# A change to a kernel

A Trainium2 kernel in Tile for eight cores. Each change is traced through the code before it is run; then its result is given, and at the end why.

## The inputs

From the reference program:

~~~python
D_MODEL = 1024
BATCH = 1
SEQ = 512
DEPTH = 1
CHUNK = 64
HEAD_DIM = 64
N_FOX_HEADS = D_MODEL // (2 * HEAD_DIM)
N_SB_HEADS = D_MODEL // (2 * HEAD_DIM)
N_HEADS = N_FOX_HEADS + N_SB_HEADS
D_FOX = N_FOX_HEADS * HEAD_DIM
D_SB = N_SB_HEADS * HEAD_DIM
D_MIX = D_FOX + D_SB
QBLOCK = 128
N_EXPERTS = 16
N_GROUPS = 4
EXPERTS_PER_GROUP = N_EXPERTS // N_GROUPS
TOP_K = 2
D_EXPERT = D_MODEL
EXPERT_BLOCK = 128
DEEPNORM_ALPHA = (2 * DEPTH) ** 0.25
DEEPNORM_BETA = (8 * DEPTH) ** -0.25
LN_EPS = 1e-5
RMS_EPS = 1e-6
N_MOD = 6
SPLIT_POINTS = (D_FOX, 2 * D_FOX, 3 * D_FOX, 4 * D_FOX, 4 * D_FOX + N_FOX_HEADS,
                4 * D_FOX + N_FOX_HEADS + D_SB, 4 * D_FOX + N_FOX_HEADS + 2 * D_SB)
N_IN = 4 * D_FOX + N_FOX_HEADS + 3 * D_SB
kernel_name = "hybrid_fox_stickbreak_grouped_moe_deepnorm"
_drawn_inputs = setup_float32
def setup_float32(seed: int = 0) -> dict:
    key = jax.random.key(0)
    ks = jax.random.split(key, 18)
    f32 = jnp.float32
    nrm = lambda k, shape, s: jax.random.normal(k, shape, f32) * s
    col_scale = jnp.concatenate([jnp.ones((2 * D_FOX,), f32), jnp.full((D_FOX,), DEEPNORM_BETA, f32),
                                 jnp.ones((D_FOX + N_FOX_HEADS + 2 * D_SB,), f32),
                                 jnp.full((D_SB,), DEEPNORM_BETA, f32)])
    return {
        "x": nrm(ks[0], (BATCH, SEQ, D_MODEL), 1.0),
        "c": nrm(ks[1], (BATCH, D_MODEL), 1.0),
        "w_mod": nrm(ks[2], (DEPTH, D_MODEL, N_MOD * D_MODEL), 0.5 * D_MODEL ** -0.5),
        "b_mod": nrm(ks[3], (DEPTH, N_MOD * D_MODEL), 0.02),
        "w_in": nrm(ks[4], (DEPTH, D_MODEL, N_IN), D_MODEL ** -0.5) * col_scale,
        "b_forget": jax.random.uniform(ks[5], (DEPTH, N_FOX_HEADS), f32, 1.0, 5.0),
        "out_norm_g": 1.0 + nrm(ks[6], (DEPTH, D_MIX), 0.02),
        "w_out": nrm(ks[7], (DEPTH, D_MIX, D_MODEL), D_MIX ** -0.5 * DEEPNORM_BETA),
        "ln1_g": 1.0 + nrm(ks[8], (DEPTH, D_MODEL), 0.02),
        "ln1_b": nrm(ks[9], (DEPTH, D_MODEL), 0.02),
        "w_router": nrm(ks[10], (D_MODEL, N_EXPERTS), D_MODEL ** -0.5),
        "b_router": nrm(ks[11], (N_EXPERTS,), 0.01),
        "w_gate": nrm(ks[12], (DEPTH, N_EXPERTS, D_MODEL, D_EXPERT), D_MODEL ** -0.5),
        "w_up": nrm(ks[13], (DEPTH, N_EXPERTS, D_MODEL, D_EXPERT), D_MODEL ** -0.5 * DEEPNORM_BETA),
        "w_down": nrm(ks[14], (DEPTH, N_EXPERTS, D_EXPERT, D_MODEL), D_EXPERT ** -0.5 * DEEPNORM_BETA),
        "ln2_g": 1.0 + nrm(ks[15], (DEPTH, D_MODEL), 0.02),
        "ln2_b": nrm(ks[16], (DEPTH, D_MODEL), 0.02),
    }
def setup_float32(seed=0):
    import zlib
    import numpy as np
    out = dict(_drawn_inputs(seed))
    spreads = {}
    factors = {'out_norm_g': 4.424, 'ln2_g': 2.874, 'ln2_b': 2.858}
    for name, (base, spread) in spreads.items():
        noise = np.random.default_rng([zlib.crc32(name.encode()), seed]).standard_normal(out[name].shape)
        drawn = base * np.exp(spread * noise) if base else spread * noise
        out[name] = __import__('jax').numpy.asarray(drawn.astype(out[name].dtype))
    for name, factor in factors.items():
        out[name] = (out[name] * factor).astype(out[name].dtype)
    return out
def setup_inputs():
    return {k: jnp.asarray(v).astype(jnp.bfloat16) for k, v in setup_float32(0).items()}
~~~

## The kernel

This version passes the check below. Parts that the changes do not touch are left out, as marked.

~~~python
from concourse import mybir
import concourse.bass as bass
from concourse.kernels.custom_comms import mesh
bf = mybir.dt.bfloat16
f32 = mybir.dt.float32
f16 = mybir.dt.float16
ACT = mybir.ActivationFunctionType
ALU = mybir.AluOpType
AX = mybir.AxisListType
# ... lines 10 to 32 stand in the diff
        def T(shape, dt, name):
            return (eb0 if name in EARLY0 else eb if name in EARLY else sb).tile(shape, dt, name=name)
        cT = T([128, 8], bf, "cT")
        wm1 = T([128, 8, 256], bf, "wm1")
        wm2 = T([128, 8, 512], bf, "wm2")
# ... lines 38 to 44 stand in the diff
        ong = T([128, 1], bf, "ong")
# ... lines 46 to 87 stand in the diff
        idb = T([128, 128], bf, "idb")
        idh = T([128, 128], f16, "idh")
        mfox = T([128, 128], bf, "mfox")
        msb = T([128, 128], bf, "msb")
        ntri = T([128, 128], bf, "ntri")
        onesf = T([128, 512], f32, "onesf")
        trif = T([128, 512], f32, "trif")
        zb = T([128, 128], bf, "zb")
        nc.vector.memset(onesb[:], 1.0)
        nc.vector.memset(nones[:], -1.0)
        nc.vector.memset(zb[:], 0.0)
        nc.vector.memset(onesf[:], 1.0)
        gp.affine_select(idb[:], onesb[:], pattern=[[1, 128]], compare_op=ALU.is_equal, fill=0.0, base=0, channel_multiplier=-1)
        nc.vector.tensor_copy(idh[:], idb[:])
        gp.affine_select(mfox[:], zb[:], pattern=[[-1, 128]], compare_op=ALU.is_ge, fill=NEG, base=0, channel_multiplier=1)
        gp.affine_select(msb[:], zb[:], pattern=[[1, 128]], compare_op=ALU.is_gt, fill=NEG, base=0, channel_multiplier=-1)
        gp.affine_select(ntri[:], nones[:], pattern=[[-1, 128]], compare_op=ALU.is_ge, fill=0.0, base=0, channel_multiplier=1)
        gp.affine_select(trif[:], onesf[:], pattern=[[1, 512]], compare_op=ALU.is_ge, fill=0.0, base=0, channel_multiplier=-1)
        sc1 = T([128, 8], f32, "sc1")
        cs = T([128, 8], f16, "cs")
        nc.scalar.activation(sc1[:], cT[:], ACT.Exp, scale=-1.0)
        nc.vector.tensor_scalar(sc1[:], sc1[:], 1.0, None, ALU.add)
        nc.vector.reciprocal(sc1[:], sc1[:])
        nc.vector.tensor_tensor(cs[:], cT[:], sc1[:], ALU.mult)
        m1 = T([128, 2], f32, "m1")
        m1all = T([128, 8, 2], f32, "m1all")
        m2 = T([1, 512], f32, "m2")
        m2d = nc.dram_tensor("m2_own", [1, 512], f32)
        m2all = nc.dram_tensor("m2_all", [8, 512], f32)
        uT = T([128, 8, 512], f16, "uT")
        qT = T([128, 512], f16, "qT")
        kT = T([128, 512], f16, "kT")
        vv = T([128, 4, 128], f16, "vv")
        gt = T([128, 4, 64], f32, "gt")
        lf = T([128, 4], f32, "lf")
        with tc.psum_pool(name="ps0", bufs=1) as ps:
            p1 = ps.tile([128, 2], f32, name="p1")
            for j in range(2):
                for k in range(8):
                    nc.tensor.matmul(p1[:, j:j + 1], wm1[:, k, j * 128:(j + 1) * 128], cs[:, k:k + 1], start=(k == 0), stop=False)
                nc.tensor.matmul(p1[:, j:j + 1], bm1[0:1, j * 128:(j + 1) * 128], onesb[0:1, 0:1], start=False, stop=True)
            nc.vector.tensor_copy(m1[:], p1[:])
            mesh.tile_mesh_allgather_device(tc, m1all[:], m1[:], "R p f -> S p R f", replica_groups=G8)
            sha = m1all[:, 0:4, :].rearrange("p r j -> p (r j)")
            sca = T([128, 8], f32, "sca")
            nc.vector.tensor_scalar(sca[:], m1all[:, 4:8, :].rearrange("p r j -> p (r j)"), 1.0, None, ALU.add)
            for k in range(8):
                px = ps.tile([128, 512], bf, name="px", bufs=4)
# ... lines 136 to 144 stand in the diff
            nc.tensor.matmul(p2[:], onesb[0:1, 0:1], bm2[:], start=False, stop=True)
            nc.vector.tensor_copy(m2[:], p2[:])
            nc.sync.dma_start(out=m2d[:], in_=m2[:])
            mesh.tile_mesh_allgather_device(tc, m2all[:], m2d[:], replica_groups=G8)
        with tc.psum_pool(name="ps1", bufs=1) as ps:
            pq = ps.tile([128, 512], f32, name="pq")
            pk = ps.tile([128, 512], f32, name="pk")
            for k in range(8):
                nc.tensor.matmul(pq[:], wqk[:, k, 0:128], uT[:, k, :], start=(k == 0), stop=(k == 7))
            for k in range(8):
                nc.tensor.matmul(pk[:], wqk[:, k, 128:256], uT[:, k, :], start=(k == 0), stop=(k == 7))
            nc.scalar.activation(qT[:], pq[:], ACT.Copy, scale=0.125)
            nc.vector.tensor_copy(kT[:], pk[:])
            fgc = T([128, 4], f32, "fgc")
            for j in range(4):
                pv = ps.tile([128, 193], f32, name="pv", bufs=4)
                for k in range(8):
                    nc.tensor.matmul(pv[:], uT[:, k, j * 128:(j + 1) * 128], wv[:, k, 0:193], start=(k == 0), stop=(k == 7))
                nc.vector.tensor_copy(vv[:, j, :], pv[:, 0:128])
                nc.scalar.activation(gt[:, j, :], pv[:, 128:192], ACT.Exp, scale=-1.0)
                nc.vector.tensor_copy(fgc[:, j:j + 1], pv[:, 192:193])
            nc.vector.tensor_scalar(gt[:], gt[:], 1.0, None, ALU.add)
            nc.vector.reciprocal(gt[:], gt[:])
            h0 = T([128, 4], f32, "h0")
            h1 = T([128, 4], f32, "h1")
            nc.vector.tensor_scalar(h0[:], fgc[:], bfg[:], None, ALU.add)
            nc.vector.tensor_scalar(h1[:], h0[:], -1.0, 40.0, ALU.mult, ALU.min)
            nc.scalar.activation(h1[:], h1[:], ACT.Exp)
# ... lines 173 to 175 left out
        Oa = T([128, 4, 128], f16, "Oa")
        nF = T([1, 512], f32, "nF")
        a2a = T([128, 8, 64], f16, "a2a")
        a2r = T([128, 8, 64], f16, "a2r")
# ... lines 180 to 184 left out
        spT = T([128, 4, 512], f16, "spT")
        wT = T([128, 4, 512], f16, "wT")
        with tc.psum_pool(name="ps2", bufs=1) as ps, tc.sbuf_pool(name="at", bufs=2) as at:
# ... lines 188 to 209 left out
            for i in range(4):
# ... lines 211 to 215 left out
                nm = at.tile([128, 1], f32, name="nm")
                nc.vector.tensor_reduce(nm[:], pl[:, 0:L], AX.X, ALU.max, negate=True)
                P = at.tile([128, 512], f16, name="P")
                nc.scalar.activation(P[:, 0:L], pl[:, 0:L], ACT.Exp, bias=nm[:], accum_out=smf[:, i:i + 1])
                pt = ps.tile([128, 512], f16, name="pt")
                for j in range(i + 1):
                    nc.tensor.transpose(pt[:, j * 128:(j + 1) * 128], P[:, j * 128:(j + 1) * 128], idh[:])
                PT = at.tile([128, 512], f16, name="PT")
                nc.vector.tensor_copy(PT[:, 0:L], pt[:, 0:L])
                po = ps.tile([128, 128], f32, name="po")
                for j in range(i + 1):
                    nc.tensor.matmul(po[:, 0:64], PT[:, j * 128:(j + 1) * 128], vv[:, j, 0:64], start=(j == 0), stop=(j == i))
                for j in range(i + 1):
                    nc.tensor.matmul(po[:, 64:128], wT[:, j, i * 128:(i + 1) * 128], vv[:, j, 64:128], start=(j == 0), stop=(j == i))
                os_ = at.tile([128, 128], f32, name="os_")
                nc.vector.tensor_copy(os_[:], po[:])
                sq = at.tile([128, 64], f32, name="sq")
                nc.scalar.activation(sq[:], os_[:, 0:64], ACT.Square, accum_out=ssf[:, i:i + 1])
                nc.scalar.activation(sq[:], os_[:, 64:128], ACT.Square, accum_out=sss[:, i:i + 1])
                t1 = at.tile([128, 1], f32, name="t1")
                nc.vector.tensor_scalar(t1[:], smf[:, i:i + 1], smf[:, i:i + 1], 64e-6, ALU.mult, ALU.mult)
                nc.vector.tensor_tensor(t1[:], ssf[:, i:i + 1], t1[:], ALU.add)
                nc.scalar.activation(rsf[:, i:i + 1], t1[:], ACT.Ln, scale=1.0 / 64)
                nc.scalar.activation(rsf[:, i:i + 1], rsf[:, i:i + 1], ACT.Exp, scale=-0.5)
                t2 = at.tile([128, 1], f32, name="t2")
                nc.vector.tensor_scalar(t2[:], sss[:, i:i + 1], 64e-6, None, ALU.add)
                nc.scalar.activation(rss[:, i:i + 1], t2[:], ACT.Ln, scale=1.0 / 64)
                nc.scalar.activation(rss[:, i:i + 1], rss[:, i:i + 1], ACT.Exp, scale=-0.5)
                nc.vector.scalar_tensor_tensor(Oa[:, i, 0:64], os_[:, 0:64], rsf[:, i:i + 1], gt[:, i, :], ALU.mult, ALU.mult)
                nc.vector.tensor_scalar(Oa[:, i, 64:128], os_[:, 64:128], rss[:, i:i + 1], None, ALU.mult)
                pot = ps.tile([128, 512], f16, name="pt")
# ... lines 247 to 299 stand in the diff
            nmx = lt.tile([64, 1], f32, name="nmx")
            pr = lt.tile([64, 16], f32, name="pr")
            sm = lt.tile([64, 1], f32, name="sm")
            nc.vector.tensor_reduce(nmx[:], plg[:], AX.X, ALU.max, negate=True)
            nc.scalar.activation(pr[:], plg[:], ACT.Exp, bias=nmx[:], accum_out=sm[:])
            nc.vector.reciprocal(sm[:], sm[:])
            nc.vector.tensor_scalar(pr[:], pr[:], sm[:], None, ALU.mult)
            sel = lt.tile([64, 4, 4], f32, name="sel")
            nc.vector.tensor_tensor(sel[:].rearrange("p a b -> p (a b)"), pr[:], br[:], ALU.add)
            pp = lt.tile([64, 4, 6], f32, name="pp")
            nc.vector.tensor_tensor(pp[:, :, 0:3], sel[:, :, 0:3], sel[:, :, 1:4], ALU.add)
            nc.vector.tensor_tensor(pp[:, :, 3:5], sel[:, :, 0:2], sel[:, :, 2:4], ALU.add)
            nc.vector.tensor_tensor(pp[:, :, 5:6], sel[:, :, 0:1], sel[:, :, 3:4], ALU.add)
            gs = lt.tile([64, 4], f32, name="gs")
            nc.vector.tensor_reduce(gs[:], pp[:], AX.X, ALU.max)
            gm = lt.tile([64, 1], f32, name="gm")
            nc.vector.tensor_reduce(gm[:], gs[:], AX.X, ALU.max)
            eq = lt.tile([64, 4], f32, name="eq")
            nc.vector.tensor_scalar(eq[:], gs[:], gm[:], None, ALU.is_equal)
# ... lines 319 to 328 stand in the diff
            sf = selm[:].rearrange("p a b -> p (a b)")
            nc.vector.max(mx[:], sf)
            nc.vector.tensor_copy(mx[:, 2:4], mx[:, 4:6])
            rp = lt.tile([64, 16], f32, name="rp")
# ... lines 333 to 399 stand in the diff
~~~

## The check

Each version is built for the chip and then run in the instruction-level simulator with its race detector on. The run must end, and the outputs must be finite and agree with the reference within bounds. A version can fail by a data race, a semaphore race, a deadlock, NaN or inf, wrong values, a read of memory that it has not written, or a refusal by the build. The simulator fills memory that was never written with NaN and refuses most reads of bytes that still belong to an earlier tile. Tile gives a tile its slot at its first write; tiles of one tag take their slots in the order in which the code first writes them, while other ready work may be reordered; a deadlock over slots is found when the kernel is built. The race detector takes semaphore waits and drains, with what follows from them, as order. Queue order serves between TensorE's matmuls and transposes, except in the row-tile case below; on another engine it does not order a compute instruction's write after an earlier compute instruction's read, whatever the distance. It also counts as data races, when nothing orders them, two engines on one PSUM bank and 32-partition quadrant, reads included; two matmuls from different row tiles of one tiling mode into one bank and quadrant; and two Pool instructions in which different Q7 cores both read or both write the same 16 partitions, the cores being counted from each operand's start partition. A wait on an engine's compute instruction covers its earlier compute instructions. Most reads of SBUF or PSUM bytes last written under another tensor's name are refused, padding included.

## Change 1, to the kernel above

~~~diff
--- before.py
+++ after.py
@@ -10,23 +10,27 @@
 G8 = [list(range(8))]
 ALPHA = 2.0 ** 0.25
 NEG = -1.0e30
+DEPTH = 4
+i32 = mybir.dt.int32
+u32 = mybir.dt.uint32
+SYNC = mybir.DependencyInfo(mybir.DependencyClass.Sync, mybir.DependencyReason.DATA)
 def input_shard_spec():
+    c8 = ("core_a", "core_b", "hbm")
     return {
-        "w_gate": (None, None, None, ("core_b", "hbm")),
-        "w_up": (None, None, None, ("core_b", "hbm")),
-        "w_down": (None, None, ("core_b", "hbm"), None),
+        "w_gate": (None, None, None, c8),
+        "w_up": (None, None, None, c8),
+        "w_down": (None, None, c8, None),
     }
 def kernel(tc, ins, outs):
     nc = tc.nc
     ds = bass.ds
     pid = nc.partition_id()
-    half = pid // 4
     I = {k: ins[k] for k in ins}
     with tc.sbuf_pool(name="sb", bufs=1) as sb:
         early = tc.sbuf_pool(name="early", bufs=1)
         eb = early.__enter__()
         EARLY = {"cT", "wm1", "wm2", "bm1", "bm2", "xs", "wqk", "wv", "bfg", "uT", "qT", "kT", "vv", "gt", "lf", "m1", "m1all", "m2",
-                 "fgc", "h0", "h1", "sca", "Oa", "nF", "spT", "wT", "trif", "mfox", "msb", "ntri", "nones", "zb", "a2a", "onesf"}
+                 "fgc", "h0", "h1", "sca", "Oa", "nF", "spT", "wT", "trif", "mfox", "msb", "ntri", "nones", "zb", "a2a", "a2r", "onesf", "wo", "xo", "u2own"}
         EARLY0 = {"cT", "wm1", "wm2", "bm1", "bm2", "xs", "wqk", "wv", "uT", "m2", "h0", "h1"}
         early0 = tc.sbuf_pool(name="early0", bufs=1)
         eb0 = early0.__enter__()
@@ -38,7 +42,7 @@
         bm1 = T([1, 256], bf, "bm1")
         bm2 = T([1, 512], bf, "bm2")
         xs = T([128, 4, 1024], bf, "xs")
-        xo = T([64, 1024], bf, "xo")
+        xo = T([128, 512], bf, "xo")
         wqk = T([128, 8, 256], bf, "wqk")
         wv = T([128, 8, 200], bf, "wv")
         bfg = T([128, 1], bf, "bfg")
@@ -46,42 +50,54 @@
         wo = T([128, 8, 1024], bf, "wo")
         wr = T([128, 8, 16], bf, "wr")
         br = T([64, 16], bf, "br")
-        lnb = T([64, 4, 1024], bf, "lnb")
-        wgu = T([128, 8, 8, 2, 256], bf, "wgu")
-        wd = T([128, 8, 2, 1024], bf, "wd")
+        lnb = T([128, 2, 512], bf, "lnb")
+        lnc = T([128, 2, 8], bf, "lnc")
+        wg = T([128, 16, 8, 128], bf, "wg")
+        wu = T([128, 16, 8, 128], bf, "wu")
+        wd = T([128, 16, 1024], bf, "wd")
+        nc.scalar.preload_act_table_set("natural_log_exp_and_others")
         q = nc.sync
+        q2 = nc.scalar
+        wmod = I["w_mod"][0]
         q.dma_start(out=cT[:], in_=I["c"][0].rearrange("(p k) -> p k", k=8))
-        wmod = I["w_mod"][0]
         q.dma_start(out=wm1[:], in_=wmod[:, ds(pid * 256, 256)].rearrange("(p k) n -> p k n", k=8))
-        q.dma_start(out=bm1[:], in_=I["b_mod"][:, ds(pid * 256, 256)])
-        q.dma_start(out=xs[:], in_=I["x"][0].rearrange("(j p) d -> p j d", p=128))
+        q2.dma_start(out=bm1[:], in_=I["b_mod"][:, ds(pid * 256, 256)])
+        q2.dma_start(out=xs[:, 0:2], in_=I["x"][0, 0:256].rearrange("(j p) d -> p j d", p=128))
+        q.dma_start(out=xs[:, 2:4], in_=I["x"][0, 256:512].rearrange("(j p) d -> p j d", p=128))
         win = I["w_in"][0].rearrange("(k p) n -> p k n", p=128)
         q.dma_start(out=wqk[:, :, 0:64], in_=win[:, :, ds(pid * 64, 64)])
         q.dma_start(out=wqk[:, :, 64:128], in_=win[:, :, ds(pid * 64 + 2056, 64)])
         q.dma_start(out=wqk[:, :, 128:192], in_=win[:, :, ds(pid * 64 + 512, 64)])
         q.dma_start(out=wqk[:, :, 192:256], in_=win[:, :, ds(pid * 64 + 2568, 64)])
-        q.dma_start(out=wv[:, :, 0:64], in_=win[:, :, ds(pid * 64 + 1024, 64)])
-        q.dma_start(out=wv[:, :, 64:128], in_=win[:, :, ds(pid * 64 + 3080, 64)])
-        q.dma_start(out=wv[:, :, 128:192], in_=win[:, :, ds(pid * 64 + 1536, 64)])
-        q.dma_start(out=wv[:, :, 192:193], in_=win[:, :, ds(pid + 2048, 1)])
-        q.dma_start(out=bfg[:], in_=I["b_forget"][:, ds(pid, 1)].partition_broadcast(128) if False else I["b_forget"][0:1, ds(pid, 1)].to_broadcast([128, 1]))
-        q.dma_start(out=ong[0:64], in_=I["out_norm_g"][0, ds(pid * 64, 64)].rearrange("(p o) -> p o", o=1))
-        q.dma_start(out=ong[64:128], in_=I["out_norm_g"][0, ds(pid * 64 + 512, 64)].rearrange("(p o) -> p o", o=1))
-        q.dma_start(out=wm2[:], in_=wmod[:, ds(pid * 512 + 2048, 512)].rearrange("(p k) n -> p k n", k=8))
-        q.dma_start(out=bm2[:], in_=I["b_mod"][:, ds(pid * 512 + 2048, 512)])
-        q.dma_start(out=xo[:], in_=I["x"][0, ds(pid * 64, 64), :])
-        q.dma_start(out=wo[0:64], in_=I["w_out"][0, 0:512, :].rearrange("(s p) d -> p s d", p=64))
-        q.dma_start(out=wo[64:128], in_=I["w_out"][0, 512:1024, :].rearrange("(s p) d -> p s d", p=64))
-        q.dma_start(out=wr[:], in_=I["w_router"].rearrange("(k p) e -> p k e", p=128))
-        q.dma_start(out=br[:], in_=I["b_router"].rearrange("(o e) -> o e", o=1).to_broadcast([64, 16]))
-        for n, nm in enumerate(("ln1_g", "ln1_b", "ln2_g", "ln2_b")):
-            q.dma_start(out=lnb[:, n, :], in_=I[nm][0:1, :].to_broadcast([64, 1024]))
+        late = []
+        late.append(q.dma_start(out=wv[:, :, 0:64], in_=win[:, :, ds(pid * 64 + 1024, 64)]))
+        late.append(q.dma_start(out=wv[:, :, 64:128], in_=win[:, :, ds(pid * 64 + 3080, 64)]))
+        late.append(q.dma_start(out=wv[:, :, 128:192], in_=win[:, :, ds(pid * 64 + 1536, 64)]))
+        late.append(q.dma_start(out=wv[:, :, 192:193], in_=win[:, :, ds(pid + 2048, 1)]))
+        late.append(q.dma_start(out=bfg[:], in_=I["b_forget"][0:1, ds(pid, 1)].to_broadcast([128, 1])))
+        late.append(q.dma_start(out=wm2[:], in_=wmod[:, ds(pid * 512 + 2048, 512)].rearrange("(p k) n -> p k n", k=8)))
+        late.append(q.dma_start(out=bm2[:], in_=I["b_mod"][:, ds(pid * 512 + 2048, 512)]))
+        late.append(q.dma_start(out=ong[0:64], in_=I["out_norm_g"][0, ds(pid * 64, 64)].rearrange("(p o) -> p o", o=1)))
+        late.append(q.dma_start(out=ong[64:128], in_=I["out_norm_g"][0, ds(pid * 64 + 512, 64)].rearrange("(p o) -> p o", o=1)))
+        for h in range(2):
+            hs, hf = slice(h * 64, h * 64 + 64), slice(h * 512, h * 512 + 512)
+            late.append(q.dma_start(out=xo[hs], in_=I["x"][0, ds(pid * 64, 64), hf]))
+            late.append(q.dma_start(out=wo[hs, :, 0:512], in_=I["w_out"][0, hf, 0:512].rearrange("(s p) d -> p s d", p=64)))
+            late.append(q.dma_start(out=wo[hs, :, 512:1024], in_=I["w_out"][0, hf, 512:1024].rearrange("(s p) d -> p s d", p=64)))
+            for n, nm in enumerate(("ln1_g", "ln1_b")):
+                late.append(q.dma_start(out=lnb[hs, n, :], in_=I[nm][0:1, hf].to_broadcast([64, 512])))
+        late.append(q.dma_start(out=wr[:], in_=I["w_router"].rearrange("(k p) e -> p k e", p=128)))
+        late.append(q.dma_start(out=br[:], in_=I["b_router"].rearrange("(o e) -> o e", o=1).to_broadcast([64, 16])))
+        for n, nm in enumerate(("ln2_g", "ln2_b")):
+            late.append(q.dma_start(out=lnc[:, n, :], in_=I[nm][0].rearrange("(k p) -> p k", p=128)))
         for g in range(4):
-            for e in range(2):
-                ex = half * 2 + (4 * g + e)
-                q.dma_start(out=wgu[:, 2 * g + e, :, 0, :], in_=I["w_gate"][0, ds(ex, 1), :, :].rearrange("o (k p) n -> p (o k) n", p=128))
-                q.dma_start(out=wgu[:, 2 * g + e, :, 1, :], in_=I["w_up"][0, ds(ex, 1), :, :].rearrange("o (k p) n -> p (o k) n", p=128))
-                q.dma_start(out=wd[:, 2 * g + e, :, :], in_=I["w_down"][0, ds(ex, 1), :, :].rearrange("o (h p) n -> p (o h) n", p=128))
+            for e in range(4 * g, 4 * g + 4, 2):
+                for t, nm in ((wg, "w_gate"), (wu, "w_up")):
+                    late.append(q.dma_start(out=t[:, e:e + 2], in_=I[nm][0, e:e + 2].rearrange("e (p k) n -> p e k n", k=8)))
+            for e in range(4 * g, 4 * g + 4, 2):
+                late.append(q.dma_start(out=wd[:, e:e + 2], in_=I["w_down"][0, e:e + 2].rearrange("e p n -> p e n")))
+        for n in range(DEPTH, len(late)):
+            tc.add_manual_dep(late[n].ins, late[n - DEPTH].ins.name, SYNC, reason="pace")
         gp = nc.gpsimd
         onesb = T([128, 128], bf, "onesb")
         nones = T([128, 128], bf, "nones")
@@ -136,9 +152,12 @@
                 for j in range(4):
                     nc.tensor.transpose(px[:, j * 128:(j + 1) * 128], xs[:, j, k * 128:(k + 1) * 128], idb[:])
                 if k % 2 == 0:
-                    nc.vector.tensor_scalar(uT[:, k, :], px[:], sca[:, k:k + 1], m1all[:, k // 2, k % 2:k % 2 + 1], ALU.mult, ALU.add)
+                    ev = nc.vector.tensor_scalar(uT[:, k, :], px[:], sca[:, k:k + 1], m1all[:, k // 2, k % 2:k % 2 + 1], ALU.mult, ALU.add)
                 else:
                     nc.scalar.activation(uT[:, k, :], px[:], ACT.Identity, bias=m1all[:, k // 2, k % 2:k % 2 + 1], scale=sca[:, k:k + 1])
+                if k == 0:
+                    for n in range(DEPTH):
+                        tc.add_manual_dep(late[n].ins, ev.ins.name, SYNC, reason="pace")
             p2 = ps.tile([1, 512], f32, name="p2")
             for k in range(8):
                 nc.tensor.matmul(p2[:], cs[:, k:k + 1], wm2[:, k, :], start=(k == 0), stop=False)
@@ -247,53 +266,106 @@
                 nc.tensor.transpose(pot[:, 0:128], Oa[:, i, :], idh[:])
                 nc.vector.tensor_scalar(a2a[:, 2 * i:2 * i + 2, :].rearrange("p a b -> p (a b)"), pot[:, 0:128], ong[:], None, ALU.mult)
         mesh.tile_mesh_alltoall_device(tc, a2r[:], a2a[:], replica_groups=G8)
-        early.__exit__(None, None, None)
-        x1 = T([64, 1024], f16, "x1")
+        mesh.tile_mesh_alltoall_device(tc, a2r[:], a2a[:], replica_groups=G8)
+        lb = sb
+        x1 = eb.tile([128, 512], f16, name="x1")
         u2own = T([128, 8, 64], f16, "u2own")
-        u2all = T([128, 8, 8, 64], f16, "u2all")
-        Gown = T([64, 16], f32, "Gown")
-        Gall = T([64, 8, 16], f32, "Gall")
-        gfb = T([64, 1024], f32, "gfb")
-        stp = T([64, 2, 6], f32, "stp")
-        mv = T([64, 2], f32, "mv")
-        rstd = T([64, 1], f32, "rstd")
-        nmr = T([64, 1], f32, "nmr")
-        eps = T([128, 1], f32, "eps")
+        gown = eb.tile([64, 32], f32, name="gown")
+        gall = lb.tile([128, 4, 32], f32, name="gall")
+        nc.vector.memset(gown[:, 20:32], 0.0)
+        x1all = lb.tile([128, 4, 1024], f16, name="x1all")
+        eps = eb.tile([128, 1], f32, name="eps")
+        eps2 = lb.tile([128, 1], f32, name="eps2")
         nc.vector.memset(eps[:], 1e-5)
+        nc.vector.memset(eps2[:], 1e-5 / ALPHA ** 2)
+        stri = lb.tile([128, 128], f16, name="stri")
+        ones1 = lb.tile([128, 128], f16, name="ones1")
+        iot = lb.tile([128, 512], f16, name="iot")
+        toki = lb.tile([128, 4], i32, name="toki")
+        tokr = lb.tile([128, 4], i32, name="tokr")
+        tok = lb.tile([128, 4], f16, name="tok")
+        esel = lb.tile([4, 4, 128], f16, name="esel")
+        ones4 = lb.tile([4, 4, 128], f16, name="ones4")
+        bmf = eb.tile([128, 128], f32, name="bmf")
+        idf = eb.tile([128, 128], f32, name="idf")
+        onek = lb.tile([128, 128], bf, name="onek")
+        zer = lb.tile([128, 16], f32, name="zer")
+        nc.vector.memset(ones1[:], 1.0)
+        nc.vector.memset(ones4[:], 1.0)
+        nc.vector.memset(onek[:], 1.0 / 1024)
+        nc.vector.memset(zer[:], 0.0)
+        gp.affine_select(stri[:], ones1[:], pattern=[[-1, 128]], compare_op=ALU.is_ge, fill=0.0, base=0, channel_multiplier=1)
+        nc.vector.tensor_scalar(stri[:], stri[:], -1.0, None, ALU.mult)
+        gp.iota(iot[:], pattern=[[1, 512]], base=0, channel_multiplier=0, allow_small_or_imprecise_dtypes=True)
+        gp.iota(toki[:], pattern=[[16, 4]], base=0, channel_multiplier=1)
+        gp.iota(tokr[:], pattern=[[0, 4]], base=0, channel_multiplier=1)
+        nc.vector.tensor_scalar(tokr[:], tokr[:], 4, None, ALU.logical_shift_right)
+        nc.vector.tensor_scalar(tokr[:], tokr[:], 48, None, ALU.mult)
+        nc.vector.tensor_tensor(tok[:], toki[:], tokr[:], ALU.add)
+        gp.affine_select(esel[:], ones4[:], pattern=[[1, 4], [0, 128]], compare_op=ALU.is_equal, fill=0.0, base=0, channel_multiplier=-1)
+        nc.vector.tensor_copy(idf[:], idb[:])
+        nc.vector.tensor_tensor(bmf[:, 0:64], idf[:, 0:64], idf[:, 64:128], ALU.add)
+        nc.vector.tensor_scalar(bmf[:, 0:64], bmf[:, 0:64], 0.5, None, ALU.mult)
+        nc.vector.tensor_copy(bmf[:, 64:128], bmf[:, 0:64])
+        gfc = lb.tile([128, 8], f32, name="gfc")
+        shp = lb.tile([128, 8], f32, name="shp")
+        scp = lb.tile([128, 8], f32, name="scp")
+        lncf = lb.tile([128, 2, 8], f32, name="lncf")
+        nc.vector.tensor_copy(lncf[:], lnc[:])
         with tc.psum_pool(name="ps3", bufs=1) as ps, tc.sbuf_pool(name="lt", bufs=1) as lt:
-            gab = lt.tile([64, 1024], f32, name="gab")
-            for n, dst in ((0, gab), (3, gfb)):
-                nc.sync.dma_start(out=dst[:], in_=m2all[2 * n:2 * n + 2, :].rearrange("r f -> (r f)").rearrange("(o f) -> o f", o=1).to_broadcast([64, 1024]))
-                nc.vector.tensor_scalar(dst[:], dst[:], 1.0, None, ALU.add)
+            gab = lt.tile([128, 512], f32, name="gab")
+            for h in range(2):
+                nc.sync.dma_start(out=gab[h * 64:h * 64 + 64], in_=m2all[h:h + 1, :].to_broadcast([64, 512]))
+            nc.vector.tensor_scalar(gab[:], gab[:], 1.0, None, ALU.add)
             shf = lt.tile([128, 8], f32, name="shf")
             scf = lt.tile([128, 8], f32, name="scf")
             nc.sync.dma_start(out=shf[:], in_=m2all[2:4, :].rearrange("r (k p) -> p (r k)", p=128))
             nc.sync.dma_start(out=scf[:], in_=m2all[4:6, :].rearrange("r (k p) -> p (r k)", p=128))
+            nc.sync.dma_start(out=gfc[:], in_=m2all[6:8, :].rearrange("r (k p) -> p (r k)", p=128))
+            nc.sync.dma_start(out=shp[:], in_=m2all[2:4, :].rearrange("r f -> (r f)").rearrange("(p k) -> p k", k=8))
+            nc.sync.dma_start(out=scp[:], in_=m2all[4:6, :].rearrange("r f -> (r f)").rearrange("(p k) -> p k", k=8))
             nc.vector.tensor_scalar(scf[:], scf[:], 1.0, None, ALU.add)
-            r1 = lt.tile([64, 1024], f32, name="r1")
-            for h in range(2):
-                py = ps.tile([64, 512], f32, name="py", bufs=2)
-                for s in range(8):
-                    nc.tensor.matmul(py[:], a2r[:, s, :], wo[:, s, h * 512:(h + 1) * 512], start=(s == 0), stop=(s == 7))
-                sl = slice(h * 512, (h + 1) * 512)
-                nc.vector.tensor_tensor(r1[:, sl], py[:], gab[:, sl], ALU.mult)
-                nc.vector.scalar_tensor_tensor(r1[:, sl], xo[:, sl], ALPHA, r1[:, sl], ALU.mult, ALU.add)
-                nc.vector.bn_stats(stp[:, h, :], r1[:, sl])
-            nc.vector.bn_aggr(mv[:], stp[:].rearrange("p a b -> p (a b)"))
-            nc.scalar.activation(rstd[:], mv[:, 1:2], ACT.Ln, bias=eps[0:64])
+            nc.vector.tensor_scalar(scp[:], scp[:], 1.0, None, ALU.add)
+            nc.vector.tensor_scalar(gfc[:], gfc[:], 1.0, 1.0 / ALPHA, ALU.add, ALU.mult)
+            r1 = lt.tile([128, 512], f32, name="r1")
+            py = ps.tile([128, 512], f32, name="py")
+            for s in range(8):
+                for h in range(2):
+                    nc.tensor.matmul(py[h * 64:h * 64 + 64, :], a2r[:, s, :], wo[:, s, h * 512:(h + 1) * 512], start=(s == 0), stop=(s == 7), skip_group_check=True)
+            stp = lt.tile([128, 6], f32, name="stp")
+            mv = lt.tile([128, 2], f32, name="mv")
+            mv2 = lt.tile([128, 2], f32, name="mv2")
+            rstd = lt.tile([128, 1], f32, name="rstd")
+            nmr = lt.tile([128, 1], f32, name="nmr")
+            nc.vector.tensor_tensor(r1[:], py[:], gab[:], ALU.mult)
+            nc.vector.scalar_tensor_tensor(r1[:], xo[:], ALPHA, r1[:], ALU.mult, ALU.add)
+            nc.vector.bn_stats(stp[:], r1[:])
+            nc.vector.bn_aggr(mv[:], stp[:])
+            nc.vector.scalar_tensor_tensor(mv[:, 1:2], mv[:, 0:1], mv[:, 0:1], mv[:, 1:2], ALU.mult, ALU.add)
+            pmv = ps.tile([128, 2], f32, name="pmv")
+            nc.tensor.matmul(pmv[:], bmf[:], mv[:], start=True, stop=True)
+            nc.vector.tensor_copy(mv2[:], pmv[:])
+            nc.vector.tensor_scalar(nmr[:], mv2[:, 0:1], mv2[:, 0:1], -1.0, ALU.mult, ALU.mult)
+            nc.vector.scalar_tensor_tensor(mv2[:, 1:2], mv2[:, 1:2], 1e-5, nmr[:], ALU.add, ALU.add)
+            nc.scalar.activation(rstd[:], mv2[:, 1:2], ACT.Ln)
             nc.scalar.activation(rstd[:], rstd[:], ACT.Exp, scale=-0.5)
-            nc.vector.scalar_tensor_tensor(nmr[:], mv[:, 0:1], -1.0, rstd[:], ALU.mult, ALU.mult)
-            for h in range(2):
-                sl = slice(h * 512, (h + 1) * 512)
-                nc.scalar.activation(r1[:, sl], r1[:, sl], ACT.Identity, bias=nmr[:], scale=rstd[:])
-                nc.vector.tensor_tensor(r1[:, sl], r1[:, sl], lnb[:, 0, sl], ALU.mult)
-                nc.vector.tensor_tensor(x1[:, sl], r1[:, sl], lnb[:, 1, sl], ALU.add)
-            pxt = ps.tile([128, 8, 64], f16, name="pxt")
-            for k in range(8):
-                nc.tensor.transpose(pxt[:, k, :], x1[:, k * 128:(k + 1) * 128], idh[0:64, 0:64])
-            for k in range(8):
-                nc.vector.tensor_scalar(u2own[:, k, :], pxt[:, k, :], scf[:, k:k + 1], shf[:, k:k + 1], ALU.mult, ALU.add)
-            mesh.tile_mesh_allgather_device(tc, u2all[:], u2own[:], "R p k t -> S p k R t", replica_groups=G8)
+            nc.vector.scalar_tensor_tensor(nmr[:], mv2[:, 0:1], -1.0, rstd[:], ALU.mult, ALU.mult)
+            nc.scalar.activation(r1[:], r1[:], ACT.Identity, bias=nmr[:], scale=rstd[:])
+            nc.vector.tensor_tensor(r1[:], r1[:], lnb[:, 0, :], ALU.mult)
+            nc.vector.tensor_tensor(x1[:], r1[:], lnb[:, 1, :], ALU.add)
+            with tc.collective(replica_groups=G8, shared_outs=[x1all[:]], sems=1) as cc:
+                (recv,) = cc.sems
+                inc = 0
+                for h in range(2):
+                    for j in range(4):
+                        inc += cc.remote_dma_broadcast_einops(x1all[:, j, h * 512:(h + 1) * 512], x1[h * 64 + 16 * j:h * 64 + 16 * j + 16, :], remote_sem=recv, repeat="R p f -> S (R p) f")
+                cc.wait_inc(recv, inc, acquire=[x1all[:]])
+            pxt = ps.tile([128, 2, 4, 64], f16, name="pxt")
+            pxv = pxt[:].rearrange("p h k t -> p k h t")
+            for k in range(4):
+                nc.tensor.transpose(pxv[:, k], x1[:, k * 128:(k + 1) * 128], idh[:])
+            for k in range(8):
+                nc.vector.tensor_scalar(u2own[:, k, :], pxt[:, k // 4, k % 4, :], scf[:, k:k + 1], shf[:, k:k + 1], ALU.mult, ALU.add)
             plg = ps.tile([64, 16], f32, name="plg")
             for k in range(8):
                 nc.tensor.matmul(plg[:], u2own[:, k, :], wr[:, k, :], start=(k == 0), stop=(k == 7))
@@ -319,10 +391,10 @@
             pm = lt.tile([64, 5], f32, name="pm")
             nc.vector.memset(pm[:, 0:1], 0.0)
             nc.vector.tensor_tensor_scan(pm[:, 1:5], eq[:], eq[:], 0.0, ALU.max, ALU.max)
-            Mg = lt.tile([64, 4, 1], f32, name="Mg")
-            nc.vector.tensor_tensor(Mg[:, :, 0], pm[:, 1:5], pm[:, 0:4], ALU.subtract)
+            Mg = gown[:, 16:20].rearrange("p (g o) -> p g o", o=1)
+            nc.vector.tensor_tensor(gown[:, 16:20], pm[:, 1:5], pm[:, 0:4], ALU.subtract)
             pen = lt.tile([64, 4, 1], f32, name="pen")
-            nc.vector.tensor_scalar(pen[:], Mg[:], 1.0, -NEG, ALU.subtract, ALU.mult)
+            nc.vector.tensor_scalar(pen[:], Mg, 1.0, -NEG, ALU.subtract, ALU.mult)
             selm = lt.tile([64, 4, 4], f32, name="selm")
             nc.vector.tensor_tensor(selm[:], sel[:], pen[:].to_broadcast([64, 4, 4]), ALU.add)
             mx = lt.tile([64, 8], f32, name="mx")
@@ -333,67 +405,175 @@
             nc.vector.match_replace(rp[:], mx[:], sf, 3.0e30)
             ch = lt.tile([64, 4, 4], f32, name="ch")
             nc.vector.tensor_tensor(ch[:].rearrange("p a b -> p (a b)"), rp[:], sf, ALU.not_equal)
-            nc.vector.tensor_tensor(ch[:], ch[:], Mg[:].to_broadcast([64, 4, 4]), ALU.mult)
+            nc.vector.tensor_tensor(ch[:], ch[:], Mg.to_broadcast([64, 4, 4]), ALU.mult)
             gw = lt.tile([64, 16], f32, name="gw")
             nc.vector.tensor_tensor(gw[:], ch[:].rearrange("p a b -> p (a b)"), pr[:], ALU.mult)
             nc.vector.tensor_reduce(sm[:], gw[:], AX.X, ALU.add)
             nc.vector.reciprocal(sm[:], sm[:])
-            nc.vector.tensor_scalar(Gown[:], gw[:], sm[:], None, ALU.mult)
-            mesh.tile_mesh_allgather_device(tc, Gall[:], Gown[:], "R p f -> S p R f", replica_groups=G8)
-        Gb = T([128, 4, 16], f32, "Gb")
-        nc.sync.dma_start(out=Gb[0:64], in_=Gall[:, 0:8:2, :])
-        nc.sync.dma_start(out=Gb[64:128], in_=Gall[:, 1:8:2, :])
-        ybuf = nc.dram_tensor("y_part", [512, 1024], bf)
-        yred = nc.dram_tensor("y_red", [64, 1024], bf)
-        with tc.psum_pool(name="ps4", bufs=1) as ps, tc.sbuf_pool(name="mo", bufs=2) as mo:
-            Y = mo.tile([128, 4, 1024], bf, name="Y", bufs=1)
-            for b in range(4):
-                py = [ps.tile([128, 512], f32, name=f"py{h}") for h in range(2)]
-                for g in range(4):
-                    hh = mo.tile([128, 4, 128], bf, name="hh")
-                    for e in range(2):
-                        pg = ps.tile([128, 512], f32, name="pg", bufs=3)
-                        for k in range(8):
-                            nc.tensor.matmul(pg[:], u2all[:, k, 2 * b:2 * b + 2, :].rearrange("p r t -> p (r t)"), wgu[:, 2 * g + e, k, :, :].rearrange("p a n -> p (a n)"), start=(k == 0), stop=(k == 7))
-                        si = mo.tile([128, 256], bf, name="si")
-                        nc.scalar.activation(si[:], pg[:, 0:256], ACT.Silu)
-                        ge = nc.vector.snap(half) if False else half
-                        nc.vector.scalar_tensor_tensor(hh[:, 2 * e:2 * e + 2, :].rearrange("p a n -> p (a n)"), pg[:, 256:512], Gb[:, b, ds(ge * 2 + (4 * g + e), 1)], si[:], ALU.mult, ALU.mult)
-                    ph = ps.tile([128, 512], bf, name="ph", bufs=2)
-                    for m in range(4):
-                        nc.tensor.transpose(ph[:, m * 128:(m + 1) * 128], hh[:, m, :], idb[:])
-                    hT = mo.tile([128, 4, 128], bf, name="hT")
-                    nc.vector.tensor_copy(hT[:].rearrange("p a n -> p (a n)"), ph[:])
-                    for m in range(4):
-                        for h in range(2):
-                            nc.tensor.matmul(py[h][:], hT[:, m, :], wd[:, 2 * g + m // 2, m % 2, h * 512:(h + 1) * 512], start=(g == 0 and m == 0), stop=(g == 3 and m == 3))
-                for h in range(2):
-                    nc.vector.tensor_copy(Y[:, b, h * 512:(h + 1) * 512], py[h][:])
-                nc.sync.dma_start(out=ybuf[b * 128:(b + 1) * 128, :], in_=Y[:, b, :])
-        mesh.tile_mesh_reducescatter_device(tc, yred[:], ybuf[:], "R (S p) f -> S p f", replica_groups=G8)
-        with tc.sbuf_pool(name="fin", bufs=1) as fi:
-            yr = fi.tile([64, 1024], bf, name="yr")
-            nc.sync.dma_start(out=yr[:], in_=yred[:])
-            r2 = fi.tile([64, 1024], f32, name="r2")
-            o2 = fi.tile([64, 1024], bf, name="o2")
-            oall = fi.tile([64, 8, 1024], bf, name="oall")
-            st2 = fi.tile([64, 2, 6], f32, name="st2")
-            mv2 = fi.tile([64, 2], f32, name="mv2")
-            rs2 = fi.tile([64, 1], f32, name="rs2")
-            nm2 = fi.tile([64, 1], f32, name="nm2")
+            nc.vector.tensor_scalar(gown[:, 0:16], gw[:], sm[:], None, ALU.mult)
+            with tc.collective(replica_groups=G8, shared_outs=[gall[:]], sems=1) as cc:
+                (recv,) = cc.sems
+                inc = 0
+                for j in range(4):
+                    inc += cc.remote_dma_broadcast_einops(gall[:, j, :], gown[16 * j:16 * j + 16, :], remote_sem=recv, repeat="R p f -> S (R p) f")
+                cc.wait_inc(recv, inc, acquire=[gall[:]])
+        early.__exit__(None, None, None)
+        with tc.psum_pool(name="ps4", bufs=1) as ps, tc.sbuf_pool(name="mo", bufs=1) as mo:
+            xsT = mo.tile([128, 8, 1024], bf, name="xsT")
+            GB = mo.tile([128, 4, 1024], f16, name="GB")
+            ych = [mo.tile([128, 1024, 4], bf, name=f"y{h}") for h in range(2)]
+            rv = [mo.tile([128, 8, 256], bf, name=f"rv{h}") for h in range(2)]
+            gp.memset(xsT[:, :, 512:1024], 0.0)
+            gp.memset(GB[:, :, 512:1024], 0.0)
+            gp.memset(ych[0][:, 0:512, :], 0.0)
+            gp.memset(ych[1][:, 0:512, :], 0.0)
+            Mh = mo.tile([128, 4, 4], f16, name="Mh")
+            nc.vector.tensor_copy(Mh[:], gall[:, :, 16:20].rearrange("p j g -> p g j"))
+            pc = ps.tile([128, 2, 16], f32, name="mi")
+            nc.tensor.matmul(pc[:, 0, :], ones1[:], Mh[:].rearrange("p g j -> p (g j)"), start=True, stop=True, skip_group_check=True)
+            nc.tensor.matmul(pc[:, 1, :], stri[:], Mh[:].rearrange("p g j -> p (g j)"), start=False, stop=True, skip_group_check=True)
+            incl = mo.tile([128, 16], f32, name="incl")
+            nc.vector.tensor_tensor_scan(incl[:], pc[:, 0, :], zer[:], 0.0, ALU.add, ALU.add)
+            ctl = mo.tile([1, 8], i32, name="ctl")
+            pt_ = mo.tile([128, 4, 4], f32, name="pt_")
+            nc.vector.tensor_tensor(pt_[:].rearrange("p g j -> p (g j)"), pc[:, 1, :], incl[:], ALU.add)
+            nc.vector.tensor_tensor(pt_[:], pt_[:], Mh[:], ALU.mult)
+            pos = mo.tile([128, 4], f32, name="pos")
+            nc.vector.tensor_reduce(pos[:], pt_[:].rearrange("p g j -> p j g"), AX.X, ALU.add)
+            P = mo.tile([128, 4, 512], f16, name="P")
+            for j in range(4):
+                nc.vector.tensor_scalar(P[:, j, :], iot[:], pos[:, j:j + 1], None, ALU.is_equal)
+            ev = incl[0:1, :].rearrange("p (g j) -> p g j", j=4)[:, :, 3]
+            nc.vector.tensor_copy(ctl[:, 4:8], ev)
+            cn = mo.tile([1, 4], f32, name="cn")
+            nc.vector.tensor_copy(cn[:], ev)
+            nc.vector.tensor_tensor(cn[:, 1:4], ev[:, 1:4], ev[:, 0:3], ALU.subtract)
+            nc.vector.tensor_scalar(cn[:], cn[:], 1.0, None, ALU.max)
+            nc.vector.tensor_copy(ctl[:, 0:4], cn[:])
+            for k in range(8):
+                px = ps.tile([128, 512], f32, name=("pg" if k % 2 == 0 else "pu"), bufs=2)
+                for j in range(4):
+                    nc.tensor.matmul(px[:], x1all[:, j, :].rearrange("p (a k) -> p k a", k=8)[:, k, :], P[:, j, :], start=(j == 0), stop=(j == 3))
+                if k % 2 == 0:
+                    nc.vector.tensor_scalar(xsT[:, k, 0:512], px[:], scp[:, k:k + 1], shp[:, k:k + 1], ALU.mult, ALU.add)
+                else:
+                    nc.scalar.activation(xsT[:, k, 0:512], px[:], ACT.Identity, bias=shp[:, k:k + 1], scale=scp[:, k:k + 1])
+            nc.scalar.preload_act_table_set("silu_and_others")
+            g4 = mo.tile([128, 4, 4], f16, name="g4")
+            g4f = mo.tile([128, 4, 4], f32, name="g4f")
+            nc.vector.tensor_reduce(g4f[:], gall[:, :, 0:16].rearrange("p j (g e) -> p j e g", e=4), AX.X, ALU.add)
+            nc.vector.tensor_copy(g4[:], g4f[:])
+            pgs = ps.tile([4, 512], f32, name="mi")
+            for j in range(4):
+                nc.tensor.matmul(pgs[:], g4[:, j, :], P[:, j, :], start=(j == 0), stop=(j == 3))
+            gsT = mo.tile([4, 512], f16, name="gsT")
+            nc.vector.tensor_copy(gsT[:], pgs[:])
+            for e in range(4):
+                pb = ps.tile([128, 512], f32, name="py", bufs=2)
+                nc.tensor.matmul(pb[:], esel[:, e, :], gsT[:], start=True, stop=True)
+                nc.scalar.activation(GB[:, e, 0:512], pb[:], ACT.Copy)
+            nreg = []
+            for g in range(4):
+                n = nc.tensor.value_load(ctl[0:1, g:g + 1], min_val=1, max_val=512)
+                sr = nc.tensor.shape_register(g)
+                nc.tensor.move_shape([sr], [[(1, n), (1, 1), (1, 1), (1, 1)]])
+                nreg.append(sr)
+            sP, sV, sA = [0], [0], [0]
+            for g in range(3):
+                sP.append(nc.gpsimd.value_load(ctl[0:1, 4 + g:5 + g], min_val=0, max_val=512))
+                sV.append(nc.vector.value_load(ctl[0:1, 4 + g:5 + g], min_val=0, max_val=512))
+                sA.append(nc.scalar.value_load(ctl[0:1, 4 + g:5 + g], min_val=0, max_val=512))
+            Pown = mo.tile([128, 4, 64], f16, name="Pown")
+            nc.vector.tensor_copy(Pown[:], P[:, :, ds(pid * 64, 64)])
+            z = ps.tile([128, 2, 64, 4], f32, name="z")
+            idxp = mo.tile([128, 4], u32, name="idxp")
+            Pp = mo.tile([128, 4, 4, 128], f16, name="Pp")
+            def gate_up(g):
+                if g == 0:
+                    src = xsT[:, :, 0:512]
+                else:
+                    xg = mo.tile([128, 8, 512], bf, name="xg", bufs=2)
+                    gp.tensor_copy(xg[:], xsT[:, :, ds(sP[g], 512)])
+                    src = xg[:]
+                sr = nreg[g]
+                hT = mo.tile([128, 4, 512], bf, name="hT", bufs=2)
+                for e in range(4):
+                    pg = ps.tile([128, 512], f32, name="pg", bufs=2)
+                    for k in range(8):
+                        nc.tensor.matmul(pg[:].shape_from_register(sr), wg[:, 4 * g + e, k, :], src[:, k, :].shape_from_register(sr), start=(k == 0), stop=(k == 7))
+                    pu = ps.tile([128, 512], f32, name="pu", bufs=2)
+                    for k in range(8):
+                        nc.tensor.matmul(pu[:].shape_from_register(sr), wu[:, 4 * g + e, k, :], src[:, k, :].shape_from_register(sr), start=(k == 0), stop=(k == 7))
+                    si = mo.tile([128, 512], f32, name="si", bufs=3)
+                    nc.scalar.activation(si[:], pg[:], ACT.Silu)
+                    gp.tensor_tensor(si[:], si[:], GB[:, e, ds(sP[g], 512)], ALU.mult)
+                    nc.vector.tensor_tensor(hT[:, e, :], pu[:], si[:], ALU.mult)
+                return hT
+            def down(g, hT):
+                sr = nreg[g]
+                for c in range(8):
+                    py = ps.tile([128, 512], f32, name="py", bufs=2)
+                    for e in range(4):
+                        nc.tensor.matmul(py[:].shape_from_register(sr), wd[:, 4 * g + e, c * 128:(c + 1) * 128], hT[:, e, :].shape_from_register(sr), start=(e == 0), stop=(e == 3))
+                    if c < 4:
+                        nc.scalar.activation(ych[0][:, ds(sA[g], 512), c], py[:], ACT.Copy, scale=gfc[:, c:c + 1])
+                    else:
+                        nc.vector.tensor_scalar(ych[1][:, ds(sV[g], 512), c - 4], py[:], gfc[:, c:c + 1], None, ALU.mult)
+            hs = gate_up(0)
+            for g in range(4):
+                hn = gate_up(g + 1) if g < 3 else None
+                down(g, hs)
+                hs = hn
+                if g == 0:
+                    for c in range(8):
+                        for j in range(4):
+                            nc.tensor.matmul(z[:, c // 4, :, c % 4], x1all[:, j, c * 128:(c + 1) * 128], Pown[:, j, :], start=(c == 0 and j == 0), stop=False, skip_group_check=True)
+                    for j in range(4):
+                        nc.vector.tensor_copy(Pp[:, j].rearrange("p i (r a) -> p i r a", a=16), P[:, j, :].rearrange("p (r i a) -> p i r a", i=4, a=16))
+                    pix = ps.tile([128, 4], f32, name="mi")
+                    for i in range(4):
+                        for j in range(4):
+                            nc.tensor.matmul(pix[:, i:i + 1], Pp[:, j, i, :], tok[:, j:j + 1], start=(i == 0 and j == 0), stop=(j == 3), skip_group_check=True)
+                    nc.vector.tensor_copy(idxp[:], pix[:])
+            nc.scalar.preload_act_table_set("natural_log_exp_and_others")
             for h in range(2):
-                sl = slice(h * 512, (h + 1) * 512)
-                nc.vector.tensor_tensor(r2[:, sl], yr[:, sl], gfb[:, sl], ALU.mult)
-                nc.vector.scalar_tensor_tensor(r2[:, sl], x1[:, sl], ALPHA, r2[:, sl], ALU.mult, ALU.add)
-                nc.vector.bn_stats(st2[:, h, :], r2[:, sl])
-            nc.vector.bn_aggr(mv2[:], st2[:].rearrange("p a b -> p (a b)"))
-            nc.scalar.activation(rs2[:], mv2[:, 1:2], ACT.Ln, bias=eps[0:64])
-            nc.scalar.activation(rs2[:], rs2[:], ACT.Exp, scale=-0.5)
-            nc.vector.scalar_tensor_tensor(nm2[:], mv2[:, 0:1], -1.0, rs2[:], ALU.mult, ALU.mult)
+                mesh.tile_mesh_alltoall_device(tc, rv[h][:], ych[h][:, 0:512, :].rearrange("p a c -> p (a c)"), "R p (S t) -> S p R t", replica_groups=G8)
+                for R in range(8):
+                    nc.tensor.matmul(z[:, h].rearrange("p t c -> p (t c)"), idb[:], rv[h][:, R, :], start=False, stop=(R == 7), skip_group_check=True)
+            zs = mo.tile([128, 2, 2, 64, 4], bf, name="zs")
             for h in range(2):
-                sl = slice(h * 512, (h + 1) * 512)
-                nc.scalar.activation(r2[:, sl], r2[:, sl], ACT.Identity, bias=nm2[:], scale=rs2[:])
-                nc.vector.tensor_tensor(r2[:, sl], r2[:, sl], lnb[:, 2, sl], ALU.mult)
-                nc.vector.tensor_tensor(o2[:, sl], r2[:, sl], lnb[:, 3, sl], ALU.add)
-            mesh.tile_mesh_allgather_device(tc, oall[:], o2[:], "R p f -> S p R f", replica_groups=G8)
-            nc.sync.dma_start(out=outs[0][0].rearrange("(r p) f -> p r f", p=64), in_=oall[:])
+                nc.vector.tensor_copy(zs[:, 0, h], z[:, h])
+                nc.scalar.activation(zs[:, 1, h], z[:, h], ACT.Square)
+            st = ps.tile([128, 2, 64], f32, name="mi")
+            for a in range(2):
+                for c in range(8):
+                    nc.tensor.matmul(st[:, a, :], onek[:], zs[:, a, c // 4, :, c % 4], start=(a == 0 and c == 0), stop=(c == 7), skip_group_check=True)
+            mn = mo.tile([128, 64, 1], f32, name="mn")
+            va = mo.tile([128, 64], f32, name="va")
+            rs = mo.tile([128, 64, 1], f32, name="rs")
+            nc.vector.tensor_copy(mn[:, :, 0], st[:, 0, :])
+            nc.vector.tensor_tensor(va[:], mn[:, :, 0], mn[:, :, 0], ALU.mult)
+            nc.vector.tensor_tensor(va[:], st[:, 1, :], va[:], ALU.subtract)
+            nc.scalar.activation(va[:], va[:], ACT.Ln, bias=eps2[:])
+            nc.scalar.activation(rs[:, :, 0], va[:], ACT.Exp, scale=-0.5)
+            zn = mo.tile([128, 2, 64, 4], f32, name="zn")
+            oT = mo.tile([128, 8, 64], bf, name="oT")
+            for h in range(2):
+                nc.vector.tensor_tensor(zn[:, h], z[:, h], mn[:].to_broadcast([128, 64, 4]), ALU.subtract)
+                nc.vector.tensor_tensor(zn[:, h], zn[:, h], rs[:].to_broadcast([128, 64, 4]), ALU.mult)
+                for c in range(4):
+                    k = 4 * h + c
+                    if c % 2 == 0:
+                        nc.vector.tensor_scalar(oT[:, k, :], zn[:, h, :, c], lncf[:, 0, k:k + 1], lncf[:, 1, k:k + 1], ALU.mult, ALU.add)
+                    else:
+                        nc.scalar.activation(oT[:, k, :], zn[:, h, :, c], ACT.Identity, bias=lncf[:, 1, k:k + 1], scale=lncf[:, 0, k:k + 1])
+            po = ps.tile([64, 1024], bf, name="py", bufs=2)
+            for c in range(8):
+                nc.tensor.transpose(po[:, c * 128:(c + 1) * 128], oT[:, c, :], idb[:])
+            fo = mo.tile([64, 1024], bf, name="fo")
+            nc.vector.tensor_copy(fo[:], po[:])
+            fat = mo.tile([128, 8, 512], bf, name="xg", bufs=2)
+            for j in range(4):
+                fa = fat[:, 2 * j:2 * j + 2, :].rearrange("p a f -> p (a f)")
+                mesh.tile_mesh_allgather_device(tc, fa, fo[16 * j:16 * j + 16, :], "R p f -> S (R p) f", replica_groups=G8)
+                nc.gpsimd.indirect_dma_start(out=outs[0][0], out_offset=bass.IndirectOffsetOnAxis(ap=idxp[:, j:j + 1], axis=0), in_=fa, in_offset=None)
~~~

### Trace

1. The diff, in order.
 - Header: `DEPTH`, `SYNC`; the shard spec becomes eight-way; `EARLY` gains `a2r`, `wo`, `xo`, `u2own`.
 - Loads: `xo` [128,512], `lnb` [128,2,512], new `lnc`, `wg`, `wu`, and `wd` now [128,16,1024]; a `late` list with manual dependencies four apart, its first four tied to the `uT` evacuation at k=0.
 - After the all-to-all: helper tiles, `x1` as [128,512] in `eb`, `x1all`, `gall`, a split-half LayerNorm, two raw collectives; PSUM `py`, `pmv`, `pxt`, `plg`.
 - Router: `Mg` becomes a view of `gown[:, 16:20]`; `gown` is broadcast.
 - Experts: `ps4` with `mi`, `pg`, `pu`, `py`, `z`; sorted tokens, register-shaped matmuls, two all-to-alls, a transposed LayerNorm, four gathers with indirect scatters.

2. Pacing: can the `late` edges form a cycle? `late[n]` waits on `late[n-4]`, and `late[0..3]` wait on `ev`. `ev` needs `xs`, `wm1`, `bm1` and the `m1all` gather, none of them late. `wm2` is `late[5]`, behind `late[1]`, and is read only by `p2` after the `px` loop. The edges are acyclic and no late tile shares a slot, so this closes.

3. Weight layout. Each `w_gate` and `w_up` shard has 128 columns. `"e (p k) n -> p e k n"` puts row 8p+k at `wg[p,e,k]`. The gather uses `"p (a k) -> p k a"`, so `xsT[p,k]` is feature 8p+k, and `scp`/`shp` use `(p k)`. They match. `wd` holds the 128 local expert rows, matching hT's partitions.

4. First LayerNorm. `py[h*64:h*64+64, :]` lies in column tiles 0 and 64, hence different quadrants of one bank. The skill page on PSUM makes groups in different quadrants of a bank independent, so the interleaved `start=(s == 0)` flags are sound. `bmf` has 0.5 where p%64 equals m%64, so `pmv` averages mean and E[x²] over both halves. `nmr` is minus mean², and `mv2[:,1:2]` becomes variance plus 1e-5. Correct.

5. `x1all`: for j, partition 16R+q receives token 64R+16j+q, with columns at h*512. `tok` is 16j+p+48*(p>>4); with p=16R+q this is 64R+16j+q. They agree, and 511 is exact in f16. `pxv[:, k]` writes (h,t) pairs; features h*512+k*128+p become `pxt[:, k // 4, k % 4]`, matching `scf`.

6. `gown`: are all 32 columns written before the broadcast? 0:16 by the gate multiply, 16:20 by the subtract, 20:32 by `memset`. Yes.

7. Sorting. `pc[:,0]` starts the bank; `pc[:,1]` uses `start=False` on disjoint columns whose bits were just cleared, so it overwrites. `stri` is -1 for p>=m, and `incl` is the inclusive running count over (g,j), so `pos` is the rank of each token. `P` is a one-hot permutation. Group g>0 starts at `ctl[4+g-1]`, group 0 at 0. With start up to 512 and length 512, the end is 1024, inside `xsT`, `GB` and `ych`.

8. PSUM in `ps4`: mi 1, pg 2, pu 2, py 2, z 1 (2*64*4*4 = 2048 B). Eight banks exactly. `po` [64,1024] bf is 2048 B and shares `py`. `ps3` takes four.

9. SBUF in bytes, each tile rounded to 32.
 - `sb`: weights 98304; lnb 2048; wr, onesb, idb, idh 1024; gall 512; x1all 8192; stri, ones1, onek 768; iot, esel, ones4 3072; zer, lncf 128; twelve small 384; five omitted statistics tiles (assumed) 160. Sum 114592.
 - `mo`: xsT 16384, GB 8192, ych 16384, rv 8192, P 4096, gsT 1024, Pown 512, Pp 4096, xg 16384, hT 8192, si 6144, zs 2048, mn/va/rs 768, zn 2048, oT 1024, fo 2048, small 384. Sum 97920.
 - Total 212512 against about 212,800, about 300 spare. The skill page on SBUF gives "≈208 KiB", and lines 173 to 184 are partly left out, so this is tight but fits on the printed lines.

10. Register shapes: `pg[:].shape_from_register(sr)` writes n columns while `ACT.Silu` reads all 512. Is the tail NaN? Tags `pg` and `pu` were filled to 512 by the eight `px` tiles (four each, two slots), and `py` by four `pb` tiles, so each slot holds finite data. Those bytes come from an earlier tile of the same tag, though. Whether the ownership check counts the operand's full shape or only the n columns written is not settled by these lines, and the Trainium skill does not say. This remains a real exposure to G.

11. Do tail values reach the output? `hT` tails are not streamed, since `down` uses the same `sr`. `py` tails land in `ych` after the group's end; the next group's later write to the same buffer by the same engine covers them. Group 3 ends at position 512, so its tail falls in the columns that are not sent (`[:, 0:512, :]`). An empty group has n=1 and writes one garbage column, overwritten or left unsent likewise. Values close.

12. `z`: one `start` at c=0, j=0 clears the bank; each later first write overwrites, then `rv` accumulates by `idb`. `gfc` carries 1/ALPHA and `eps2` carries 1e-5/ALPHA², which leaves the normalised result unchanged. The pairs `tensor_copy`/`Square` on `z` are two engines in one bank, but within one tensor, so Tile orders them.

13. Output: `Pp` column (r,a) is position 64r+16i+a, the same row as `fa` partition 16R+p for j=i. `idxp` holds distinct tokens, so no destination row repeats. `fat` waits for an `xg` slot whose readers are done.

14. Engines: every `gp` operand is SBUF. Transposes keep their input dtype (`pxt` f16, `po` bf). VectorE pairs have one PSUM input at most, for example `pu` with `si`. The `lt` and `ps3` pools close before `early`, so the stack order holds. The second all-to-all line resends the same `a2a` to `a2r`, and `py` reads after it.

15. Weighing: no certain fault was found. The riskiest access is the full-width read of `pg`, with the px/pb pre-fill and the unstreamed tail keeping the numbers right; its ownership is the main doubt, then the roughly 300 spare bytes. The forecast is a pass.

Verdict before the run: it passes the check (chance of passing: 70 in 100).

### Result

The version read memory that it had not written, or went out of bounds.

~~~text
concourse.bass_interp.WorkerFailure: Worker process crashed during simulation: 1 (exit code 1), 2 (exit code 1), 3 (exit code 1), 4 (exit code 1), 5 (exit code 1), 6 (exit code 1), 7 (exit code 1), 8 (exit code 1)
Worker 1 raised RuntimeError: Attempt to read data for psum tensor pg_1077 (id: 57) accessed memory that's potentially conflicting with
- pg_894 (line 454, id: 47)
(The other workers' errors are in this exception's `raised`, and on stderr.)
~~~

## Trying a fix

Step 10 names this exposure. `pg_1077` is the first gate tile of `gate_up`; by tile order `pg_894` is the `px` of k=4, whose slot it takes. The same slip stands in `pu` and in `down`'s `py`. Each bank needs one lasting tensor, filled to 512 columns once.

~~~diff
--- before.py
+++ after.py
@@ -430,4 +430,7 @@
             Mh = mo.tile([128, 4, 4], f16, name="Mh")
             nc.vector.tensor_copy(Mh[:], gall[:, :, 16:20].rearrange("p j g -> p g j"))
+            PG = [ps.tile([128, 512], f32, name=f"pg{h}") for h in range(2)]
+            PU = [ps.tile([128, 512], f32, name=f"pu{h}") for h in range(2)]
+            PY = [ps.tile([128, 512], f32, name=f"py{h}") for h in range(2)]
             pc = ps.tile([128, 2, 16], f32, name="mi")
             nc.tensor.matmul(pc[:, 0, :], ones1[:], Mh[:].rearrange("p g j -> p (g j)"), start=True, stop=True, skip_group_check=True)
@@ -452,5 +455,5 @@
             nc.vector.tensor_copy(ctl[:, 0:4], cn[:])
             for k in range(8):
-                px = ps.tile([128, 512], f32, name=("pg" if k % 2 == 0 else "pu"), bufs=2)
+                px = (PG if k % 2 == 0 else PU)[k // 2 % 2]
                 for j in range(4):
                     nc.tensor.matmul(px[:], x1all[:, j, :].rearrange("p (a k) -> p k a", k=8)[:, k, :], P[:, j, :], start=(j == 0), stop=(j == 3))
@@ -470,5 +473,5 @@
             nc.vector.tensor_copy(gsT[:], pgs[:])
             for e in range(4):
-                pb = ps.tile([128, 512], f32, name="py", bufs=2)
+                pb = PY[e % 2]
                 nc.tensor.matmul(pb[:], esel[:, e, :], gsT[:], start=True, stop=True)
                 nc.scalar.activation(GB[:, e, 0:512], pb[:], ACT.Copy)
@@ -499,8 +502,8 @@
                 hT = mo.tile([128, 4, 512], bf, name="hT", bufs=2)
                 for e in range(4):
-                    pg = ps.tile([128, 512], f32, name="pg", bufs=2)
+                    pg = PG[e % 2]
                     for k in range(8):
                         nc.tensor.matmul(pg[:].shape_from_register(sr), wg[:, 4 * g + e, k, :], src[:, k, :].shape_from_register(sr), start=(k == 0), stop=(k == 7))
-                    pu = ps.tile([128, 512], f32, name="pu", bufs=2)
+                    pu = PU[e % 2]
                     for k in range(8):
                         nc.tensor.matmul(pu[:].shape_from_register(sr), wu[:, 4 * g + e, k, :], src[:, k, :].shape_from_register(sr), start=(k == 0), stop=(k == 7))
@@ -513,5 +516,5 @@
                 sr = nreg[g]
                 for c in range(8):
-                    py = ps.tile([128, 512], f32, name="py", bufs=2)
+                    py = PY[c % 2]
                     for e in range(4):
                         nc.tensor.matmul(py[:].shape_from_register(sr), wd[:, 4 * g + e, c * 128:(c + 1) * 128], hT[:, e, :].shape_from_register(sr), start=(e == 0), stop=(e == 3))
@@ -568,5 +571,5 @@
                     else:
                         nc.scalar.activation(oT[:, k, :], zn[:, h, :, c], ACT.Identity, bias=lncf[:, 1, k:k + 1], scale=lncf[:, 0, k:k + 1])
-            po = ps.tile([64, 1024], bf, name="py", bufs=2)
+            po = ps.tile([64, 1024], bf, name="mi")
             for c in range(8):
                 nc.tensor.transpose(po[:, c * 128:(c + 1) * 128], oT[:, c, :], idb[:])
~~~

The `px` and `pb` passes write all 512 columns of the six tiles, so every later tail was last written under the same name and is finite. PSUM stays at eight banks: two each for `PG`, `PU`, `PY`, then `mi` and `z`; `po` takes `mi` after `st` is read. Reuse now rests on Tile's tracking within a tensor for register-shaped writes. A later fault in the collectives or the scatter may still be hidden, which weighs more. Chance of passing: 72 in 100.

The patched version passed the check.

The run confirms that the ownership fault is gone and that no second fault follows; nothing was run on a chip, and no hunk was tested alone. The patch quiets the check: the tails hold the same old values and reach no output either way. It gives up no part of the change and adds no buffer. "Each bank needs one lasting tensor" is too wide: `mi` still rotates, its readers no wider than its writers.

## Why change 1 failed

The deciding rule is the check's: most reads of bytes last written under another tile's name are refused, whatever values they hold. Before the change every matmul into `pg` had the full 512 columns that the tile's readers took, so a reused slot changed owner whole. Here the counts of the four groups sum to 512, so at least three matmul widths fall short of the Silu's.

The Trainium skill's PSUM page says that bytes a matmul does not write keep their old, readable data. Only the checker objects (chip not run).

The trace in hindsight. Step 10 reached the exact place and left it open: "Whether the ownership check counts the operand's full shape or only the n columns written is not settled by these lines". The check's text settles it: it refuses most reads of bytes that still belong to an earlier tile, and `pg[:]` on the Silu carries no register shape. The pre-fill counted in step 10 answers NaN, not ownership. Step 15 ranked this as a doubt, although at least three groups must be short. The SBUF tiles counted in step 9 stand unchanged in the patched version, which built and passed. Step 11's account of the tails holds and is why the patched version gives right values.

To carry over. When a matmul into a fresh tile of a reused tag is cut by a runtime shape, compare its written columns with the full-width reader's, and ask which tile owns the rest; an earlier fill under another tile of the tag does not count.
